# A change to a kernel

A Trainium2 kernel in raw Bass. Each change is traced through the code before it is run; then its result is given, and at the end why.

## The inputs

From the reference program:

~~~python
D_MODEL = 1024
BATCH = 1
SEQ = 128
DEPTH = 1
DEC_BATCH = 1
DEC_SEQ = 512
PAST_LEN = 128
GRID_W = 64
N_HEADS_M = 8
HEAD_DIM_M = 128
D_MLSTM = N_HEADS_M * HEAD_DIM_M
CHUNK = 64
POOL_WINDOWS = (2, 4, 8, 16)
N_POOL_GROUPS = 4
POOL_GROUP_DIM = 128
D_POOL = N_POOL_GROUPS * POOL_GROUP_DIM
N_EXPERT_GROUPS = 4
EXPERTS_PER_GROUP = 4
N_EXPERTS = N_EXPERT_GROUPS * EXPERTS_PER_GROUP
D_EXPERT = 512
TOP_K_IN_GROUP = 2
IN_SPLITS = (D_MLSTM, D_MLSTM, D_MLSTM, D_MLSTM, 4 * N_HEADS_M, D_POOL, D_MODEL, D_MODEL)
D_IN = 4 * D_MLSTM + 4 * N_HEADS_M + D_POOL + 2 * D_MODEL
GATE_OFFSET = 4 * D_MLSTM
EPS = 1e-6
NEG = -1e30
kernel_name = "hybrid_mlstm_pool_hiermoe_diffusion_step"
~~~

The reference program's inputs, by name, type and shape:

~~~text
x_prompt: float32 [1, 128, 1024]
x_sample: float32 [1, 512, 1024]
state_C: float32 [1, 1, 2, 8, 128, 128]
state_n: float32 [1, 1, 2, 8, 128]
state_m: float32 [1, 1, 2, 8]
c: float32 [1, 1024]
c_ctx: float32 [1024]
w_mod: float32 [1, 1024, 6144]
b_mod: float32 [1, 6144]
g_norm1: float32 [1, 1024]
w_in: float32 [1, 1024, 6688]
b_in: float32 [1, 6688]
gn_gain: float32 [1, 1024]
w_pool_grp: float32 [1, 4, 128, 128]
pool_scale: float32 [1, 512]
w_proj_a: float32 [1, 1024, 1024]
w_proj_b: float32 [1, 512, 1024]
w_out: float32 [1, 1024, 1024]
g_norm2: float32 [1, 1024]
w_router_grp: float32 [1, 1024, 4]
b_router_grp: float32 [1, 4]
w_router_exp: float32 [1, 1024, 4, 4]
b_router_exp: float32 [1, 4, 4]
w_exp_gate: float32 [1, 16, 1024, 512]
w_exp_up: float32 [1, 16, 1024, 512]
w_exp_down: float32 [1, 16, 512, 1024]
g_final: float32 [1024]
~~~

## The kernel

This version passes the check below. Parts that the changes do not touch are left out, as marked.

~~~python
import concourse.bass as bass
from concourse import mybir
from contextlib import ExitStack
import numpy as np
F32 = mybir.dt.float32
F32R = mybir.dt.float32r
I32 = mybir.dt.int32
ALU = mybir.AluOpType
ACT = mybir.ActivationFunctionType
AX = mybir.AxisListType.X
P = 128
D = 1024
KT = D // P
TC, TL = 128, 512
T = TC + TL
NT = T // P
NL = TL // P
HALF = T // 2
H = 8
# ... lines 20 to 27 left out
CH = 2048
NRAW = 4
EG, EE = 4, 4
NE = EG * EE
DE = 512
FT = DE // P
SLOTS = 128
# ... lines 35 to 37 left out
ERAW, ESPL = 4, 3
# ... lines 39 to 44 left out
N_O, N_G, N_B, N_A, N_OUT = 4, 8, 2, 4, 4
# ... lines 46 to 50 left out
AT_O = AT_MOD2 + N_MOD2
AT_G = AT_O + N_O
AT_B = AT_G + N_G
AT_A = AT_B + N_B
AT_OUT = AT_A + N_A
C_ID, C_ONE, C_FWD, C_BWD, C_STRICT, C_IOTA, C_NEGF, C_NEGB = (P * i for i in range(8))
# ... lines 57 to 61 left out
C_END = C_EPS + 1
# ... lines 63 to 65 left out
        self.eng, self.sem, self.base, self.n = eng, sem, 0, 0
    def on(self, ins):
        ins.then_inc(self.sem, 1)
        self.n += 1
    def wait(self):
        self.eng.wait_ge(self.sem, self.base + self.n)
    def do(self, ins):
        self.on(ins)
        self.wait()
    def enter(self, base):
        self.base, self.n = base, 0
def layer_kernel(nc, x_d, c_d, wst_d, wg_d, bg_d, col_d, wpool_d, wr_d, br_d, st_d, m0_d, cst_d,
                 rcnt_d, wexp_d, y_d, so_d, mo_d):
    ctx = ExitStack()
    with ctx:
        base = -(-nc.sbuf_base // 32) * 32
        ctx.enter_context(nc.sbuf_tensor("arena", [P, 207 * 256], F32))
        def at(name, kib, shape, dt=F32):
            return nc.alloc_sbuf_tensor_at(name, shape, dt, offset=base + int(kib * 1024))
        def sem(name):
            return ctx.enter_context(nc.semaphore(name))
        cst = at("cst", 0, [P, C_END])
        ident, ones = cst[:, C_ID:C_ID + P], cst[:, C_ONE:C_ONE + P]
        iota = cst[:, C_IOTA:C_IOTA + P]
        eps = cst[:, C_EPS:C_EPS + 1]
        col = at("col", 4.25, [P, W_END])
        mod = at("mod", 4.875, [P, 48, 2])
        gain = at("gain", 5.25, [P, KT, 2])
# ... lines 94 to 108 left out
        wr = at("wr", 7.25, [P, KT, EG + NE])
        br = at("br", 7.875, [P, EG + NE])
        raw = [at(f"raw{s}", 8 + 8 * s, [P, CH]) for s in range(NRAW)]
        whi = [at(f"whi{s}", 40 + 16 * s, [P, CH], F32R) for s in range(2)]
        wlo = [at(f"wlo{s}", 48 + 16 * s, [P, CH], F32R) for s in range(2)]
        hhi = at("hhi", 72, [P, KT, T], F32R)
        hlo = at("hlo", 92, [P, KT, T], F32R)
        hn = at("hn", 112, [P, KT, T])
# ... lines 117 to 121 left out
        TMP = 182.75
# ... lines 123 to 134 left out
        S = at("S", 51, [P, 20 * P])
# ... lines 136 to 146 left out
        TH = at("TH", 132, [P, 2 * KT, T])
# ... lines 148 to 154 left out
        mgh = at("mgh", 112, [P, KT, T], F32R)
        mgl = at("mgl", TMP, [P, KT, T], F32R)
        xres = at("xres", 132, [P, KT, T])
# ... lines 158 to 164 stand in the diff
        selT = at("selT", 61, [P, 2, T], F32R)
        th = at("th", 66, [P, DE])
        act_ = at("act", 68, [P, DE])
        aTh = at("aTh", 70, [P, FT, SLOTS], F32R)
# ... lines 169 to 173 left out
        tkh = at("tkh", 152, [P, NT, D], F32R)
        tkl = at("tkl", 172, [P, NT, D], F32R)
        wtok = at("wtok", 195, [P, NT, NE])
        rank = at("rank", 195.5, [P, NT, NE + 2])
        RT = 196
        lg = at("lg", RT, [P, NT, EG + NE])
        r5 = at("r5", RT + 0.5, [P, 12, NT])
        goh = at("goh", RT + 1, [P, NT, EG])
        les = at("les", RT + 1.125, [P, NT, EE])
        o1 = at("o1", RT + 1.25, [P, NT, EE])
        o2 = at("o2", RT + 1.375, [P, NT, EE])
# ... lines 185 to 192 stand in the diff
            return ps[:, 2 * (e % 4):2 * (e % 4) + 2, 0:HALF]
        def halves(ap):
            return ap.rearrange("p (a n) -> p a n", a=2)
        def f32(t):
            return t.bitcast(F32)
        d_const, d_x, d_st, d_pool, d_wp, d_xr = (sem(n) for n in (
            "d_const", "d_x", "d_st", "d_pool", "d_wp", "d_xr"))
        raw_full = [sem(f"raw_full{s}") for s in range(NRAW)]
        raw_free = [sem(f"raw_free{s}") for s in range(NRAW)]
        hi_ready = sem("hi_ready")
        blk_ready, blk_free = sem("blk_ready"), sem("blk_free")
        s_csil, s_sq, s_ssq, s_rstd, s_hn, s_hhi, s_hlo = (sem(n) for n in (
            "s_csil", "s_sq", "s_ssq", "s_rstd", "s_hn", "s_hhi", "s_hlo"))
        s_wgh, s_wgl, s_gps, s_gate, s_lsg, s_grow, s_gtok = (sem(n) for n in (
            "s_wgh", "s_wgl", "s_gps", "s_gate", "s_lsg", "s_grow", "s_gtok"))
        s_init, s_mrow, s_modT = sem("s_init"), sem("s_mrow"), sem("s_modT")
        s_pick, s_qst, s_kst, s_m, s_kw, s_sc, s_sev, s_tdg, s_exp, s_p, s_pv, s_nm = (
            sem(n) for n in ("s_pick", "s_qst", "s_kst", "s_m", "s_kw", "s_sc", "s_sev", "s_tdg",
                             "s_exp", "s_p", "s_pv", "s_nm"))
        m_free, qc5_free, qc1_free, pv6_free, pv7_free = (sem(n) for n in (
            "m_free", "qc5_free", "qc1_free", "pv6_free", "pv7_free"))
        s_o, s_hd, s_yh, s_yl = (sem(n) for n in ("s_o", "s_hd", "s_yh", "s_yl"))
        s_pool, s_ybh, s_mg, s_mgh, s_mgl, s_xr = (sem(n) for n in (
            "s_pool", "s_ybh", "s_mg", "s_mgh", "s_mgl", "s_xr"))
        s_sq2, s_ssq2, s_rs2, s_h2, s_lg, s_ex, s_am, s_rk, s_tkp, s_tk, s_tkl, s_cnt = (sem(n) for n in (
            "s_sq2", "s_ssq2", "s_rs2", "s_h2", "s_lg", "s_ex", "s_am", "s_rk", "s_tkp", "s_tk",
            "s_tkl", "s_cnt"))
        e_full = [sem(f"e_full{s}") for s in range(ERAW)]
        e_free = [sem(f"e_free{s}") for s in range(ERAW)]
        e_hi, e_mm = sem("e_hi"), sem("e_mm")
        e_th, e_act, e_sel, e_selp, e_selT, e_cmb, e_add, e_gat, e_aTp = (sem(n) for n in (
            "e_th", "e_act", "e_sel", "e_selp", "e_selT", "e_cmb", "e_add", "e_gat", "e_aTp"))
# ... lines 225 to 230 stand in the diff
        v_head, v_item, a_head = sem("dve_head_steps"), sem("dve_item_steps"), sem("act_loop_steps")
        block = ctx.enter_context(nc.Block())
        E_V, E_G8, E_U, E_O, E_Y, E_TH, E_PL, E_B, E_A, E_OUT, E_END = (
            16, 32, 33, 37, 45, 53, 69, 73, 81, 89, 97)
        CV, CU, CO, CTH, CB, CA, COUT = 8, 12, 14, 18, 26, 28, 32
# ... lines 236 to 239 left out
        def _(sp):
# ... lines 241 to 246 left out
            for s in range(NRAW):
                sp.sem_inc(raw_free[s], 1)
            for s in range(ERAW):
                sp.sem_inc(e_free[s], 1)
# ... lines 251 to 254 left out
            sp.wait_ge(blk_ready, E_OUT)
            for s in range(ERAW):
                if s == ERAW - 1:
                    sp.wait_ge(blk_ready, E_END)
                sp.dma_start(eraw[s][:, :], wexp_d[0, s, :, :]).then_inc(e_full[s], 16)
# ... lines 260 to 273 left out
        @block.gpsimd
        def _(gp):
# ... lines 276 to 281 stand in the diff
            def pick_rows(h):
                for d in range(2):
                    row = cst[0:R16, bass.ds(h + (C_ID + d * H), 1)]
                    gp.tensor_tensor(pick[d][:, :], ones[0:R16, :], row.broadcast_to([R16, P]),
# ... lines 286 to 290 left out
            gp.wait_ge(pv7_free, 1 + 3 * H)
# ... lines 292 to 295 left out
            gp.wait_ge(s_nm, H)
            gp.wait_ge(d_pool, 16)
            for g, w in enumerate(WIN):
# ... lines 299 to 339 left out
                st.do(gp.tensor_tensor(CP[1 - src][:, 0:TC], cs, rcnt[:, g, 0:TC], ALU.mult))
                st.do(gp.tensor_tensor(U[:, g, 0:TC], CP[1 - src][:, 0:TC], U[:, g, 0:TC],
                                       ALU.subtract))
            gp.dma_start(wpool[:, :, :], wpool_d).then_inc(d_wp, 16)
# ... lines 344 to 354 stand in the diff
            act.sem_inc(blk_free, 4)
            st = Steps(act, a_steps)
            def split_hi(slot, use, p):
                act.wait_ge(raw_full[slot], (use + 1) * 16)
                act.activation(whi[p][:, :], raw[slot][:, :], ACT.Copy).then_inc(hi_ready, 1)
            def inv_rms(out, in_, n, sem_):
                st.do(act.activation(out, in_, ACT.Ln, bias=eps, scale=1.0 / n))
                act.activation(out, out, ACT.Exp, scale=-0.5).then_inc(sem_, 1)
            act.wait_ge(d_const, 16 * N_SMALL)
            act.activation(csil[:, :, 2:4], cin[:, :, :], ACT.Tanh, scale=0.5).then_inc(s_csil, 1)
            act.activation(wgh[:, :, :], wgr[:, :, :], ACT.Copy).then_inc(s_wgh, 1)
            act.wait_ge(d_x, 16)
            for k in range(KT):
                act.activation(hn[:, k, :], xT[:, k, :], ACT.Square).then_inc(s_sq, 1)
            act.wait_ge(s_ssq, 1)
# ... lines 370 to 380 left out
            act.activation(halves(gI[:, :]), ps[0:R16, 6:8, 0:HALF], ACT.Identity,
                           bias=bg[0:R16, :]).then_inc(s_gate, 1)
            act.activation(halves(gF[:, :]), ps[32:32 + R16, 6:8, 0:HALF], ACT.Identity,
                           bias=bg[32:32 + R16, :]).then_inc(s_gate, 1)
# ... lines 385 to 388 left out
            with act.Fori(0, N_QK // NRAW) as i:
                for j in range(NRAW):
                    split_hi((j + 1) % NRAW, i + AT_QK // NRAW + (j + 1) // NRAW, (j + 1) % 2)
                    for b in range(2):
                        e = 2 * j + b
                        act.wait_ge(blk_ready, i * 8 + e + 1)
                        act.activation(halves(QK[:, i * 8 + e, :]), pair(e), ACT.Identity,
                                       bias=col[:, bass.ds(i * 8 + e + B_IN, 1)])\
# ... lines 397 to 404 left out
            for v in range(H):
# ... lines 406 to 409 left out
                act.activation(halves(vst[v % 2][:, :]), pair(e), ACT.Identity,
                               bias=col[:, 16 + v:17 + v]).then_inc(blk_free, 1)
# ... lines 412 to 427 left out
            for j in range(N_U):
# ... lines 429 to 431 left out
                for b in range(2):
                    e = E_U + 2 * j + b
                    act.wait_ge(blk_ready, e + 1)
                    act.activation(halves(U[:, 2 * j + b, :]), pair(e), ACT.Identity,
                                   bias=col[:, 24 + 2 * j + b:25 + 2 * j + b]).then_inc(blk_free, 1)
            act.wait_ge(s_gtok, 1)
            def scores_weights(i, hp, last=False):
                h, dg, off = i * 2 + hp, DG[hp], OFF[hp]
                def off_exp(d, j, o, t0, n):
                    act.activation(off[d][:, o:o + n], ps[:, 2 + d, t0:t0 + n], ACT.Exp,
                                   bias=a_tok[:, j + 1, bass.ds(h + d * H, 1)])
# ... lines 443 to 460 left out
                for d in range(2):
                    act.activation(kw[hp][d][:, :], ps[:, 4, 2 * P:3 * P], ACT.Copy,
                                   scale=ws_tok[:, bass.ds(h + d * H, 1)]).then_inc(s_kw, 1)
# ... lines 464 to 466 left out
                if not last:
                    act.activation(kst[:, :], QK[:, h + (H + 1), :], ACT.Copy).then_inc(s_kst, 1)
            def final_state(i, hp):
                h = i * 2 + hp
                act.wait_ge(s_pv, h * 6 + 6)
                act.activation(stC[:, :, h, :], ps[:, 7, 0:2 * V1].rearrange(
                    "p (d n) -> p d n", n=V1), ACT.Copy).then_inc(pv7_free, 1)
            def mod_row(i, hp):
                c1 = AT_MOD2 + 2 * hp + 1
                act.wait_ge(raw_free[c1 % NRAW], i + c1 // NRAW + 2)
                act.activation(mrow[:, :], ps[0:4, 0, 0:2 * P], ACT.Copy).then_inc(s_mrow, 1)
            act.activation(kst[:, :], QK[:, H, :], ACT.Copy).then_inc(s_kst, 1)
# ... lines 479 to 486 left out
                mod_row(i + 1, 0)
            i = H // 2 - 1
# ... lines 489 to 497 stand in the diff
                for b in range(2):
                    e, f = E_O + 2 * j + b, 2 * j + b
                    act.wait_ge(blk_ready, e + 1)
                    act.activation(halves(O[:, f, :]), pair(e), ACT.Tanh, scale=0.5,
                                   bias=col[:, 28 + f:29 + f]).then_inc(blk_free, 1)
# ... lines 503 to 506 left out
            with act.Fori(0, N_G // NRAW) as i:
                for j in range(NRAW):
                    c = AT_G + j + 1
                    split_hi(c % NRAW, i + c // NRAW, (j + 1) % 2)
                    for b in range(2):
                        f = 2 * j + b
                        act.wait_ge(blk_ready, i * 8 + E_TH + f + 1)
                        act.activation(halves(TH[:, i * 8 + f, :]), pair(E_TH + f), ACT.Tanh,
                                       scale=0.5, bias=col[:, bass.ds(i * 8 + 36 + f, 1)])\
                           .then_inc(blk_free, 1)
            for g in range(NG):
                act.wait_ge(blk_ready, E_PL + g + 1)
                act.activation(halves(ybh[:, g, :]), pair(E_PL + g), ACT.Copy,
                               scale=col[:, P_S + g:P_S + g + 1]).then_inc(s_ybh, 1)
            split_hi((AT_B + 1) % NRAW, (AT_B + 1) // NRAW, 1)
            for k in range(KT):
                act.activation(hhi[:, k, :], Y[:, k, :], ACT.Copy, scale=half_gn[:, k:k + 1])\
                   .then_inc(s_yh, 1)
# ... lines 525 to 538 stand in the diff
            def expert_hi(c, n=0, used=True):
                act.wait_ge(e_full[c % ERAW], (n * (ECH // ERAW) + c // ERAW + 1) * 16)
                if used:
# ... lines 542 to 561 stand in the diff
                               ps[:, 4 + 2 * a:6 + 2 * a, :], ACT.Copy).then_inc(e_xgh, 1)
            def tanh_gate(x, n):
                act.wait_ge(e_mm, n * ECH + 4 * x + 4)
                act.activation(th[:, :], ps[:, 0, :], ACT.Tanh, scale=0.5).then_inc(e_th, 1)
            def act_hi(x, n):
                act.wait_ge(e_aTp, n * 2 + x + 1)
                act.activation(aTh[:, :, :].rearrange("p f n -> p (f n)"), ps[:, 0, :],
                               ACT.Copy).then_inc(e_aTh, 1)
            def out_hi(x, n):
# ... lines 571 to 573 left out
                act.activation(yh[:, x, :].rearrange("p (a n) -> p a n", a=2), ps[:, 2:4, :],
                               ACT.Copy, scale=wslot[:, x:x + 1]).then_inc(e_yh, 1)
# ... lines 576 to 613 left out
        def _(dve):
            st = Steps(dve, v_steps)
            def split_lo(slot, p, ci):
                dve.wait_ge(hi_ready, ci + 1)
                dve.tensor_tensor(wlo[p][:, :], raw[slot][:, :], f32(whi[p][:, :]), ALU.subtract)\
                   .then_inc(raw_free[slot], 1)
            def by(ap, shape):
                return ap.broadcast_to(shape)
# ... lines 622 to 648 left out
            def modulate(dst, src, k, shift):
                return [dve.tensor_scalar(dst[:, k, a:b], src[:, k, a:b], gain[:, k, c:c + 1],
                                          mod[:, shift + k, c:c + 1], ALU.mult, ALU.add)
                        for c, a, b in ((0, 0, TC), (1, TC, T))]
# ... lines 653 to 720 left out
            def products(i, hp):
                h, dg, off = i * 2 + hp, DG[hp], OFF[hp]
                dve.wait_ge(s_sev, h * 5 + 5)
                for d in range(2):
# ... lines 725 to 728 left out
                    ins = dve.tensor_tensor(diag, diag, S[:, :].rearrange(
# ... lines 730 to 733 left out
                    for j in (range(0, 3), range(1, 4))[d]:
                        o = (OFF_F, OFF_B)[d][j - d]
                        t0, n = ((j + 1) * P, (3 - j) * P) if d == 0 else (0, j * P)
                        ins = dve.tensor_tensor(off[d][:, o:o + n], off[d][:, o:o + n],
# ... lines 738 to 760 left out
            def outputs(i, hp, last=False):
# ... lines 762 to 778 left out
                if not last:
                    dve.tensor_copy(qst[:, :], QK[:, h + 1, TC:T]).then_inc(s_qst, 1)
                assert hs.n == HEAD_STEPS, hs.n
            dve.tensor_copy(qst[:, :], QK[:, 0, TC:T]).then_inc(s_qst, 1)
# ... lines 783 to 791 left out
            i = H // 2 - 1
            exponents(i, 1)
            numerators(i, 0)
            products(i, 1)
# ... lines 796 to 804 stand in the diff
            for t in range(NT):
                hv = Vt[:, t, :, 0:DH]
                st.do(dve.tensor_tensor(tmp, hv, hv, ALU.mult))
                ins = dve.tensor_reduce(hss[:, t, :], tmp, AX, ALU.add)
                if t < NT - 1:
                    st.do(ins)
                else:
                    ins.then_inc(s_hd, 1)
# ... lines 813 to 820 left out
            for k in range(KT):
                e = E_Y + k
                dve.wait_ge(blk_free, 4 + E_Y)
                dve.wait_ge(blk_ready, e + 1)
# ... lines 825 to 832 left out
            for g in range(NG):
                dve.wait_ge(s_ybh, g + 1)
                dve.scalar_tensor_tensor(halves(ybl[:, g, :]), pair(E_PL + g),
                                         col[:, P_S + g:P_S + g + 1], halves(f32(ybh[:, g, :])),
                                         ALU.mult, ALU.subtract).then_inc(blk_free, 1)
            split_lo((AT_B + 1) % NRAW, 1, CB + 1)
            for k in range(KT):
                dve.wait_ge(s_yh, k + 1)
                dve.scalar_tensor_tensor(hlo[:, k, :], Y[:, k, :], half_gn[:, k:k + 1],
                                         f32(hhi[:, k, :]), ALU.mult, ALU.subtract).then_inc(s_yl, 1)
                e = E_B + k
                dve.wait_ge(blk_ready, e + 1)
# ... lines 845 to 851 left out
            for k in range(KT):
                e = E_A + k
                dve.wait_ge(blk_free, 4 + E_B + k + 1)
                dve.wait_ge(blk_ready, e + 1)
                dve.scalar_tensor_tensor(halves(TH[:, KT + k, :]), halves(TH[:, KT + k, :]), 1.0,
                                         pair(e), ALU.add, ALU.mult).then_inc(blk_free, 1)
                dve.wait_ge(blk_free, 4 + e + 1)
                dve.tensor_tensor(TH[:, k, :], TH[:, k, :], TH[:, KT + k, :], ALU.add)\
# ... lines 860 to 870 stand in the diff
                e = E_OUT + k
                dve.wait_ge(blk_ready, e + 1)
                pa, pb = ps[:, 2 * (e % 4), :], ps[:, 2 * (e % 4) + 1, :]
                for j, (c, src, a, b) in enumerate(((0, pa[:, 0:TC], 0, TC),
# ... lines 875 to 879 left out
                dve.sem_inc(blk_free, 1)
                dve.sem_inc(s_xr, 1)
                if k in (0, 2):
                    ci = COUT + 2 + k // 2
                    split_lo((AT_OUT + 2 + k // 2) % NRAW, ci % 2, ci)
            def expert_lo(c, n=0):
                dve.wait_ge(e_hi, n * ECH + c + 1)
                dve.tensor_tensor(elo[c % ESPL][:, :], eraw[c % ERAW][:, :],
                                  f32(ehi[c % ESPL][:, :]), ALU.subtract)\
                   .then_inc(e_free[c % ERAW], 1)
# ... lines 890 to 903 stand in the diff
            def first_max(out, vals, mx):
                st.do(dve.tensor_tensor(t5[:, :, :], vals, over(mx, 4), ALU.is_equal))
                wt = cst[:, C_WT:C_WT + 4 * NT].rearrange("p (t n) -> p t n", n=4)
# ... lines 907 to 914 stand in the diff
            dve.tensor_tensor(t4[:, :, :], gl, over(gm, EG), ALU.subtract).then_inc(s_ex, 1)
            first_max(goh[:, :, :], gl, gm)
            le = lg[:, :, EG:].rearrange("p t (g e) -> p t g e", g=EG)
            st.do(dve.tensor_tensor(t16[:, :, :, :], le, by(goh[:, :, :].unsqueeze(3),
# ... lines 919 to 925 left out
            st.do(dve.tensor_reduce(v2, les[:, :, :], AX, ALU.max))
            dve.tensor_tensor(ed, v2, v1, ALU.subtract).then_inc(s_ex, 1)
            first_max(o2[:, :, :], les[:, :, :], v2)
# ... lines 929 to 938 stand in the diff
            st.do(dve.tensor_scalar(wa, wa, 0.5, None, ALU.mult))
            st.do(dve.tensor_tensor(wb, wa, ed, ALU.mult))
            st.on(dve.tensor_tensor(o1[:, :, :], o1[:, :, :], over(wa, EE), ALU.mult))
            st.do(dve.tensor_tensor(o2[:, :, :], o2[:, :, :], over(wb, EE), ALU.mult))
            st.do(dve.tensor_tensor(o1[:, :, :], o1[:, :, :], o2[:, :, :], ALU.add))
# ... lines 944 to 972 stand in the diff
                          for x in (xgh, xgl))
                dve.tensor_tensor(lo, ps[:, 4 + 2 * a:6 + 2 * a, :], f32(hi), ALU.subtract)\
                   .then_inc(e_xgl, 1)
# ... lines 976 to 991 left out
            def act_lo(x, n):
                dve.wait_ge(e_aTh, n * 2 + x + 1)
                dve.tensor_tensor(aTl[:, :, :].rearrange("p f n -> p (f n)"), ps[:, 0, :],
                                  f32(aTh[:, :, :]).rearrange("p f n -> p (f n)"),
                                  ALU.subtract).then_inc(e_aTl, 1)
            def out_lo(x, n):
                dve.wait_ge(e_yh, n * 2 + 3 + x)
                dve.scalar_tensor_tensor(yl[:, x, :].rearrange("p (a n) -> p a n", a=2),
# ... lines 1000 to 1006 stand in the diff
            rounds = dve.value_load(rounds_i[0:1, 0:1], min_val=1, max_val=ROUNDS)
            with dve.Fori(0, rounds) as r:
# ... lines 1009 to 1042 left out
            for k in range(KT):
                dve.scalar_tensor_tensor(yout[:, k, :], xres[:, k, :], col[:, G_F + k:G_F + k + 1],
                                         rs2[:, :], ALU.mult, ALU.mult).then_inc(s_yo, 1)
        @block.tensor
        def _(pe):
            def mm(out, lhsT, rhs, start, stop):
                return nc.tensor.matmul(out, lhsT, rhs, start=start, stop=stop)
            def three(groups, lh, ll, rh, rl, start, stop):
                for l, r, a, b in ((lh, rh, start, False), (lh, rl, False, False),
                                   (ll, rh, False, stop)):
                    for out, cut in groups:
                        last = mm(out, l, cut(r), a, b)
# ... lines 1055 to 1074 stand in the diff
                    last = mm(out, csil[:, k, 2 - 2 * c2:6 - 2 * c2],
# ... lines 1076 to 1081 stand in the diff
                q = c // 2
# ... lines 1083 to 1094 stand in the diff
                                           ident[0:4, 0:4])
            last.then_inc(s_modT, 1)
            pe.wait_ge(s_wgl, 1)
# ... lines 1098 to 1107 left out
            def v_rows(v, e):
# ... lines 1109 to 1114 left out
                last.then_inc(blk_ready, 1)
# ... lines 1116 to 1164 left out
            def values(i, hp, last=False):
# ... lines 1166 to 1184 left out
                for b in range(2):
                    ins = mm(ps[:, 5, 4 * b:4 * b + 4], mrow[:, b * P:(b + 1) * P], ident[0:4, 0:4],
# ... lines 1187 to 1205 left out
                for d in range(2):
                    ins = mm(ps[:, 7, d * V1:(d + 1) * V1], kw[hp][d][:, :], Vt[:, 0, h, :],
# ... lines 1208 to 1233 left out
            for k in range(H):
# ... lines 1235 to 1241 left out
                last.then_inc(blk_ready, 1)
# ... lines 1243 to 1247 left out
            for g in range(NG):
# ... lines 1249 to 1253 left out
                last.then_inc(blk_ready, 1)
            pe.wait_ge(blk_free, 4 + E_B)
            for j in range(N_B):
                dense(AT_B + j, j % 2, E_B + 4 * j, rh=ybh, rl=ybl, kt=NG)
# ... lines 1258 to 1279 stand in the diff
                for k in range(KT):
# ... lines 1281 to 1297 stand in the diff
                    for t in range(NT):
                        for src in (tkh, tkl):
                            last = mm(out, src[:, t, k * P:(k + 1) * P], sel[:, t, :],
# ... lines 1301 to 1318 left out
            def chunk(c, n):
                pe.wait_ge(e_free[c % ERAW], n * (ECH // ERAW) + c // ERAW + 2)
# ... lines 1321 to 1326 stand in the diff
                        last = three([(ps[:, c // 2, :], lambda w, k=k: w[:, k * DE:(k + 1) * DE])],
                                     xgh[:, kk, x * SLOTS:(x + 1) * SLOTS],
                                     xgl[:, kk, x * SLOTS:(x + 1) * SLOTS], hi, lo,
# ... lines 1330 to 1348 left out
            pe.wait_ge(s_tkl, NT)
            pe.wait_ge(e_sel, 1)
            gather()
            pe.wait_ge(s_cnt, 1)
            rounds = pe.value_load(rounds_i[0:1, 0:1], min_val=1, max_val=ROUNDS)
# ... lines 1354 to 1360 stand in the diff
                        combine(n * KT, k)
                    inner_T(0, n)
# ... lines 1363 to 1378 left out
                    pe.wait_ge(e_sel, n + 2)
# ... lines 1380 to 1383 left out
                    down(1, n)
            pe.wait_ge(e_xgl, rounds * (NPAIR * 2) + 2)
# ... lines 1386 to 1397 stand in the diff
    c[:, C_ID:C_ID + P] = r == q
    c[:, C_ONE:C_ONE + P] = 1
    c[:, C_STRICT:C_STRICT + P] = r < q
# ... lines 1401 to 1416 left out
def _layout(i):
# ... lines 1418 to 1441 left out
    wr = np.concatenate([i["w_router_grp"][0], i["w_router_exp"][0].reshape(D, NE)], 1)
    br = np.concatenate([i["b_router_grp"][0], i["b_router_exp"][0].reshape(NE)])
    st = np.concatenate([i["state_C"][0, 0], i["state_n"][0, 0][..., None]], -1)
# ... lines 1445 to 1450 left out
    cst, rcnt = _constants()
# ... lines 1452 to 1468 left out
    for name, shape in _OUTS:
# ... lines 1470 to 1478 left out
~~~

## The check

Each version is built for the chip and then run in the instruction-level simulator with its race detector on. The run must end, and the outputs must be finite and agree with the reference within bounds. A version can fail by a data race, a semaphore race, a deadlock, NaN or inf, wrong values, a read of memory that it has not written, or a refusal by the build. The simulator fills memory that was never written with NaN and refuses most reads of bytes that still belong to an earlier tile.

## Change 1, to the kernel above

~~~diff
--- before.py
+++ after.py
@@ -158,7 +158,7 @@
         n2 = at("n2", 152, [P, KT, T])
         h2 = at("h2", 112, [P, KT, T])
         rs2 = at("rs2", 192.5, [P, T])
-        eraw = [at(f"eraw{s}", o, [P, CH]) for s, o in enumerate((72, 80, 88, 199))]
+        eraw = [at(f"eraw{s}", o, [P, CH]) for s, o in enumerate((72, 80, 88, 199.25))]
         ehi = [at(f"ehi{s}", 8 + 16 * s, [P, CH], F32R) for s in range(ESPL)]
         elo = [at(f"elo{s}", 16 + 16 * s, [P, CH], F32R) for s in range(ESPL)]
         sel = at("sel", 56, [P, NT, 2 * SLOTS], F32R)
@@ -185,8 +185,10 @@
         t4 = at("t4", RT + 1.5, [P, NT, EE])
         t5 = at("t5", RT + 1.625, [P, NT, EE])
         t16 = at("t16", RT + 1.75, [P, NT, EG, EE])
-        am = at("am", RT + 2.25, [P, NT, NE])
-        thr = at("thr", RT + 2.75, [P, 8])
+        am = at("am", RT + 2.25, [P, NT + 1, NE])
+        thr = at("thr", RT + 2.625, [P, 8])
+        cum = at("cum", RT + 2.65625, [P, NT + 1, NE])
+        lgT = at("lgT", 52, [EG + NE, T])
         yout = at("yout", 152, [P, KT, T])
         ps = ctx.enter_context(nc.psum_tensor("ps", [P, 8, 512], F32))
         def pair(e):
@@ -225,6 +227,8 @@
         e_xgh, e_xgl, e_aTh, e_aTl, e_yh, e_yl = (sem(n) for n in (
             "e_xgh", "e_xgl", "e_aTh", "e_aTl", "e_yh", "e_yl"))
         s_round = sem("s_round")
+        s_hn2, s_sum, s_lgp, s_lgT, s_sumf, s_sum1 = (sem(n) for n in (
+            "s_hn2", "s_sum", "s_lgp", "s_lgT", "s_sumf", "s_sum1"))
         s_sqf, s_ssf, s_rsf, s_out = sem("s_sqf"), sem("s_ssf"), sem("s_rsf"), sem("s_out")
         s_yo, s_sto = sem("s_yo"), sem("s_sto")
         a_steps, v_steps, g_steps = sem("act_steps"), sem("dve_steps"), sem("pool_steps")
@@ -276,6 +280,15 @@
             st = Steps(gp, g_steps)
             gp.memset(gOne[:, :], 1.0).then_inc(s_init, 1)
             gp.memset(Vt[:, :, :, DH:V1], 1.0).then_inc(s_init, 1)
+            def sum_squares(sq, done):
+                gp.wait_ge(done[0], 1)
+                for k in range(1, KT):
+                    gp.wait_ge(done[0], k + 1)
+                    if k > 1:
+                        gp.wait_ge(done[1], k - 1)
+                    gp.tensor_tensor(sq[:, 0, :], sq[:, 0, :], sq[:, k, :], ALU.add)\
+                      .then_inc(done[1], 1)
+            sum_squares(hn, (s_sq, s_sum1))
             gp.wait_ge(s_gtok, 1)
             gp.dma_start(stC[:, :, :, :], st_d).then_inc(d_st, 16)
             gp.wait_ge(blk_ready, E_O)
@@ -344,11 +357,13 @@
             gp.sem_inc(s_pool, 1)
             gp.wait_ge(s_mgl, KT)
             gp.dma_start(xres[:, :, :], x_d).then_inc(d_xr, 16)
+            sum_squares(n2, (s_sq2, s_sum))
             gp.wait_ge(s_rs2, 1)
             for x in range(2):
                 gp.memset(f32(yh[:, x, :]), 0.0).then_inc(e_yh, 1)
                 gp.memset(f32(yl[:, x, :]), 0.0).then_inc(e_yl, 1)
             gp.memset(f32(selT[:, :, :]), 0.0).then_inc(e_selT, 1)
+            sum_squares(h2, (s_sqf, s_sumf))
         @block.scalar
         def _(act):
             act.dma_start(xT[:, :, :], x_d).then_inc(d_x, 16)
@@ -489,9 +504,10 @@
             scores_weights(i, 1, last=True)
             final_state(i, 0)
             mod_row(i, 1)
+            act.wait_ge(s_p, H)
+            split_hi(AT_O % NRAW, AT_O // NRAW, 0)
             final_state(i, 1)
             act.wait_ge(s_nm, H)
-            split_hi(AT_O % NRAW, AT_O // NRAW, 0)
             for j in range(N_O):
                 c = AT_O + j + 1
                 split_hi(c % NRAW, c // NRAW, (j + 1) % 2)
@@ -525,14 +541,18 @@
             done = [E_B + 4, E_B + 8] + [E_A + 2 * j + 2 for j in range(6)]
             for j in range(N_A + N_OUT):
                 c = AT_A + j
-                act.wait_ge(blk_ready, done[j])
-                split_hi(c % NRAW, c // NRAW, j % 2)
-                if 2 <= j < 2 + N_A:
-                    if j == 2:
-                        act.wait_ge(s_yl, KT)
-                    for k in (2 * j - 4, 2 * j - 3):
-                        act.wait_ge(s_mg, k + 1)
-                        act.activation(mgh[:, k, :], TH[:, k, :], ACT.Copy).then_inc(s_mgh, 1)
+                if j == 2:
+                    act.wait_ge(s_yl, KT)
+                ks = range(max(2 * j - 4, 0), 2 * j - 2) if j < 2 + N_A else ()
+                if j < 1 + N_A:
+                    act.wait_ge(blk_ready, done[j])
+                    split_hi(c % NRAW, c // NRAW, j % 2)
+                for k in ks:
+                    act.wait_ge(s_mg, k + 1)
+                    act.activation(mgh[:, k, :], TH[:, k, :], ACT.Copy).then_inc(s_mgh, 1)
+                if j >= 1 + N_A:
+                    act.wait_ge(blk_ready, done[j])
+                    split_hi(c % NRAW, c // NRAW, j % 2)
             for k in range(KT):
                 act.wait_ge(s_xr, k + 1)
                 act.activation(n2[:, k, :], xres[:, k, :], ACT.Square).then_inc(s_sq2, 1)
@@ -542,20 +562,32 @@
                     act.wait_ge(e_mm, n * ECH + c - ESPL + 1)
                 act.activation(ehi[c % ESPL][:, :], eraw[c % ERAW][:, :], ACT.Copy)\
                    .then_inc(e_hi, 1)
-            act.wait_ge(blk_ready, E_END)
-            for c in range(ESPL):
-                expert_hi(c, used=False)
             act.wait_ge(s_ssq2, 1)
             inv_rms(halves(rs2[:, :]), ps[:, 0:2, 0:HALF], D, s_rs2)
+            for k in range(KT):
+                act.wait_ge(s_hn2, k + 1)
+                for c, a, b in ((0, 0, TC), (1, TC, T)):
+                    ins = act.activation(h2[:, k, a:b], h2[:, k, a:b], ACT.Identity,
+                                         bias=mod[:, 24 + k, c:c + 1], scale=gain[:, k, c:c + 1])
+                ins.then_inc(s_h2, 1)
+            act.wait_ge(s_lgp, 1)
+            act.activation(halves(lgT[:, :]), ps[0:EG + NE, 2:4, 0:HALF], ACT.Copy)\
+               .then_inc(s_lgT, 1)
+            def token_hi(t):
+                act.wait_ge(s_tkp, t + 1)
+                act.activation(tkh[:, t, :].rearrange("p (a n) -> p a n", a=2),
+                               ps[:, 4 + 2 * (t % 2):6 + 2 * (t % 2), :], ACT.Copy)\
+                   .then_inc(s_tk, 1)
+            for t in range(2):
+                token_hi(t)
             act.wait_ge(s_ex, 1)
             act.activation(t4[:, :, :], t4[:, :, :], ACT.Exp).then_inc(s_lg, 1)
             act.wait_ge(s_ex, 2)
             act.activation(r5[:, 4, :], r5[:, 4, :], ACT.Exp).then_inc(s_lg, 1)
-            for t in range(NT):
-                act.wait_ge(s_tkp, t + 1)
-                act.activation(tkh[:, t, :].rearrange("p (a n) -> p a n", a=2),
-                               ps[:, 4 + 2 * (t % 2):6 + 2 * (t % 2), :], ACT.Copy)\
-                   .then_inc(s_tk, 1)
+            for t in range(2, NT):
+                token_hi(t)
+            for c in range(ESPL):
+                expert_hi(c, used=False)
             def tokens_hi(a, count):
                 act.wait_ge(e_gat, count)
                 act.activation(xgh[:, 4 * a:4 * a + 4, :].rearrange("p (b k) n -> p b (k n)", b=2),
@@ -796,9 +828,9 @@
             outputs(i, 0)
             dve.wait_ge(s_nm, H - 1)
             numerators(i, 1)
+            split_lo(AT_O % NRAW, 0, CO)
             outputs(i, 1, last=True)
             dve.wait_ge(s_nm, H)
-            split_lo(AT_O % NRAW, 0, CO)
             split_lo((AT_O + 1) % NRAW, 1, CO + 1)
             tmp = Y[:, 0:2, :].rearrange("p a n -> p (a n)")[:, 0:H * DH].rearrange(
                 "p (h n) -> p h n", n=DH)
@@ -860,11 +892,14 @@
                    .then_inc(s_mg, 1)
                 if k % 2 == 1:
                     ci = CA + 2 + k // 2
-                    split_lo((AT_A + 2 + k // 2) % NRAW, ci % 2, ci)
+                    if k < KT - 1:
+                        split_lo((AT_A + 2 + k // 2) % NRAW, ci % 2, ci)
                     for kk in (k - 1, k):
                         dve.wait_ge(s_mgh, kk + 1)
                         dve.tensor_tensor(mgl[:, kk, :], TH[:, kk, :], f32(mgh[:, kk, :]),
                                           ALU.subtract).then_inc(s_mgl, 1)
+                    if k == KT - 1:
+                        split_lo((AT_A + 2 + k // 2) % NRAW, ci % 2, ci)
             dve.wait_ge(d_xr, 16)
             st.wait()
             for k in range(KT):
@@ -890,14 +925,24 @@
             st.do(dve.scalar_tensor_tensor(gain[:, :, :], mod[:, 32:40, :], 1.0,
                                            by(col[:, G_2:G_2 + KT].unsqueeze(2), [P, KT, 2]),
                                            ALU.add, ALU.mult))
-            for c in range(ESPL):
-                expert_lo(c)
+            st.on(dve.memset(am[:, NT, :], 0.0))
+            st.on(dve.memset(cum[:, 0, :], 0.0))
             dve.wait_ge(s_rs2, 1)
             for k in range(KT):
-                st.do(dve.tensor_tensor(h2[:, k, :], xres[:, k, :], rs2[:, :], ALU.mult))
-                ctx_part, lat_part = modulate(h2, h2, k, 24)
-                st.on(ctx_part)
-                lat_part.then_inc(s_h2, 1)
+                dve.tensor_tensor(h2[:, k, :], xres[:, k, :], rs2[:, :], ALU.mult).then_inc(s_hn2, 1)
+            def token_lo(t):
+                dve.wait_ge(s_tk, t + 1)
+                dve.tensor_tensor(tkl[:, t, :].rearrange("p (a n) -> p a n", a=2),
+                                  ps[:, 4 + 2 * (t % 2):6 + 2 * (t % 2), :],
+                                  f32(tkh[:, t, :]).rearrange("p (a n) -> p a n", a=2),
+                                  ALU.subtract).then_inc(s_tkl, 1)
+            def choose(q):
+                at_ = slice(0, 2) if q is None else bass.ds(q * 2 + 2, 2)
+                shape = [P, NT, 2, SLOTS]
+                dve.tensor_tensor(sel[:, :, :].rearrange("p t (x n) -> p t x n", x=2),
+                                  by(iota.unsqueeze(1).unsqueeze(1), shape),
+                                  by(rank[:, :, at_].unsqueeze(3), shape), ALU.is_equal)\
+                   .then_inc(e_sel, 1)
             gm, se, v1, v2, ed, pw, wa, wb = (r5[:, i, :] for i in range(8))
             def over(ap, n):
                 return by(ap.unsqueeze(2), [P, NT, n])
@@ -907,8 +952,10 @@
                 st.do(dve.tensor_tensor(t5[:, :, :], t5[:, :, :], wt, ALU.mult))
                 st.do(dve.tensor_reduce(r5[:, 8, :], t5[:, :, :], AX, ALU.max))
                 st.do(dve.tensor_tensor(out, t5[:, :, :], over(r5[:, 8, :], 4), ALU.is_equal))
+            for t in range(2):
+                token_lo(t)
             dve.wait_ge(s_rk, 1)
-            st.do(dve.tensor_tensor(lg[:, :, :], ps[:, 2, 0:NT * (EG + NE)].rearrange(
+            st.do(dve.tensor_tensor(lg[:, :, :], ps[:, 0, 0:NT * (EG + NE)].rearrange(
                 "p (t n) -> p t n", t=NT), by(br[:, :].unsqueeze(1), [P, NT, EG + NE]), ALU.add))
             gl = lg[:, :, 0:EG]
             st.do(dve.tensor_reduce(gm, gl, AX, ALU.max))
@@ -929,10 +976,14 @@
             st.on(dve.tensor_tensor(t5[:, :, :], o1[:, :, :], o2[:, :, :], ALU.add))
             dve.wait_ge(s_lg, 2)
             st.wait()
-            am4 = am[:, :, :].rearrange("p t (g e) -> p t g e", g=EG)
+            am4 = am[:, 0:NT, :].rearrange("p t (g e) -> p t g e", g=EG)
             gb = by(goh[:, :, :].unsqueeze(3), [P, NT, EG, EE])
             dve.tensor_tensor(am4, by(t5[:, :, :].unsqueeze(2), [P, NT, EG, EE]), gb, ALU.mult)\
                .then_inc(s_am, 1)
+            dve.wait_ge(s_am, 1)
+            for t in range(NT):
+                st.do(dve.tensor_tensor(cum[:, t + 1, :], cum[:, t, :], am[:, t, :], ALU.add))
+            dve.sem_inc(s_am, 1)
             st.do(dve.tensor_reduce(se, t4[:, :, :], AX, ALU.add))
             st.do(dve.scalar_tensor_tensor(pw, ed, 1.0, se, ALU.add, ALU.mult))
             st.do(dve.reciprocal(wa, pw))
@@ -944,29 +995,22 @@
             st.do(dve.tensor_tensor(wtok[:, :, :].rearrange("p t (g e) -> p t g e", g=EG),
                                     by(o1[:, :, :].unsqueeze(2), [P, NT, EG, EE]), gb, ALU.mult))
             dve.wait_ge(s_rk, 2)
-            rk = ps[:, 3, 0:NT * NE].rearrange("p (t n) -> p t n", t=NT)
-            st.do(dve.scalar_tensor_tensor(rank[:, :, 0:NE], rk, 1.0, am[:, :, :], ALU.add, ALU.mult))
+            rk = ps[:, 1, 0:NT * NE].rearrange("p (t n) -> p t n", t=NT)
+            st.do(dve.scalar_tensor_tensor(rank[:, :, 0:NE], rk, 1.0, am[:, 0:NT, :], ALU.add,
+                                            ALU.mult))
             st.do(dve.tensor_scalar(rank[:, :, 0:NE], rank[:, :, 0:NE], -1.0, None, ALU.add))
             st.do(dve.tensor_scalar(rank[:, :, NE:NE + 2], rank[:, :, 0:2], -float(SLOTS), None,
                                     ALU.add))
-            st.do(dve.tensor_reduce(thr[:, 5:6], ps[:, 3, NT * NE:NT * NE + NE], AX, ALU.max))
+            st.do(dve.tensor_reduce(thr[:, 5:6], ps[:, 1, NT * NE:NT * NE + NE], AX, ALU.max))
             st.do(dve.tensor_scalar(thr[:, 0:5], cst[:, C_THR:C_THR + ROUNDS], thr[:, 5:6], None,
                                     ALU.is_lt))
             st.do(dve.tensor_reduce(thr[:, 6:7], thr[:, 0:5], AX, ALU.add))
             dve.tensor_copy(rounds_i[0:1, 0:1], thr[0:1, 6:7]).then_inc(s_cnt, 1)
-            for t in range(NT):
-                dve.wait_ge(s_tk, t + 1)
-                dve.tensor_tensor(tkl[:, t, :].rearrange("p (a n) -> p a n", a=2),
-                                  ps[:, 4 + 2 * (t % 2):6 + 2 * (t % 2), :],
-                                  f32(tkh[:, t, :]).rearrange("p (a n) -> p a n", a=2),
-                                  ALU.subtract).then_inc(s_tkl, 1)
-            def choose(q):
-                at_ = slice(0, 2) if q is None else bass.ds(q * 2 + 2, 2)
-                shape = [P, NT, 2, SLOTS]
-                dve.tensor_tensor(sel[:, :, :].rearrange("p t (x n) -> p t x n", x=2),
-                                  by(iota.unsqueeze(1).unsqueeze(1), shape),
-                                  by(rank[:, :, at_].unsqueeze(3), shape), ALU.is_equal)\
-                   .then_inc(e_sel, 1)
+            choose(None)
+            for t in range(2, NT):
+                token_lo(t)
+            for c in range(ESPL):
+                expert_lo(c)
             def tokens_lo(a, count):
                 dve.wait_ge(e_xgh, count)
                 hi, lo = (x[:, 4 * a:4 * a + 4, :].rearrange("p (b k) n -> p b (k n)", b=2)
@@ -1000,7 +1044,6 @@
                                          ps[:, 2:4, :], wslot[:, x:x + 1],
                                          f32(yh[:, x, :]).rearrange("p (a n) -> p a n", a=2),
                                          ALU.mult, ALU.subtract).then_inc(e_yl, 1)
-            choose(None)
             for a in range(2):
                 tokens_lo(a, a + 1)
             dve.wait_ge(s_cnt, 1)
@@ -1055,20 +1098,23 @@
                 return last
             def cut_half(a):
                 return lambda r: r[:, a * HALF:(a + 1) * HALF]
-            def block_out(e, wh, wl, kt, at_w, rh, rl):
+            def block_out(e, wh, wl, kt, at_w, rh, rl, ready=None):
                 groups = [(pair(e)[:, a, :], cut_half(a)) for a in range(2)]
                 for k in range(kt):
+                    if ready is not None:
+                        pe.wait_ge(ready, k + 1)
                     o = at_w + k * P
                     last = three(groups, wh[:, o:o + P], wl[:, o:o + P], rh[:, k, :], rl[:, k, :],
                                  k == 0, k == kt - 1)
                 return last
             def chunk_split(slot, use):
                 pe.wait_ge(raw_free[slot], use + 2)
-            def dense(c, p, e0, i=0, rh=hhi, rl=hlo, kt=KT, per_i=0, between=None):
+            def dense(c, p, e0, i=0, rh=hhi, rl=hlo, kt=KT, per_i=0, ready=None):
                 chunk_split(c % NRAW, i + c // NRAW)
                 for b in range(CH // (kt * P)):
                     pe.wait_ge(blk_free, i * per_i + e0 + b + 1)
-                    block_out(e0 + b, whi[p], wlo[p], kt, b * kt * P, rh, rl).then_inc(blk_ready, 1)
+                    block_out(e0 + b, whi[p], wlo[p], kt, b * kt * P, rh, rl,
+                              ready if b == 0 else None).then_inc(blk_ready, 1)
             def mod_chunk(slot, use, out, c2):
                 pe.wait_ge(raw_full[slot], (use + 1) * 16)
                 for k in range(KT):
@@ -1076,6 +1122,11 @@
                               raw[slot][:, k * 2 * P:(k + 1) * 2 * P],
                               k == 0 and c2 == 0, k == KT - 1 and c2 == 1)
                 last.then_inc(raw_free[slot], 1)
+            def square_sums(sq, summed, done):
+                pe.wait_ge(summed, KT - 1)
+                for a in range(2):
+                    last = mm(ps[:, a, 0:HALF], ones, sq[:, 0, a * HALF:(a + 1) * HALF], True, True)
+                last.then_inc(done, 1)
             pe.wait_ge(d_const, 16 * N_SMALL)
             pe.wait_ge(s_csil, 4)
             for c in range(N_MOD1):
@@ -1083,12 +1134,7 @@
                 mod_chunk(c % NRAW, c // NRAW, ps[0:4, 2 + q // 2, (q % 2) * 2 * P:
                                                   (q % 2 + 1) * 2 * P], c % 2)
                 if c == N_MOD1 // 2 - 1:
-                    for k in range(KT):
-                        pe.wait_ge(s_sq, k + 1)
-                        for a in range(2):
-                            last = mm(ps[:, a, 0:HALF], ones, hn[:, k, a * HALF:(a + 1) * HALF],
-                                      k == 0, k == KT - 1)
-                    last.then_inc(s_ssq, 1)
+                    square_sums(hn, s_sum1, s_ssq)
             for b in range(8):
                 pe.wait_ge(s_mrow, b // 4 + 1)
                 last = nc.tensor.transpose(ps[:, 4, 4 * b:4 * b + 4], mrow1[:, b * P:(b + 1) * P],
@@ -1258,22 +1304,17 @@
             pe.wait_ge(s_yl, KT)
             for j in range(N_A):
                 dense(AT_A + j, j % 2, E_A + 2 * j)
-            pe.wait_ge(s_mgl, KT)
             for j in range(N_OUT):
-                dense(AT_OUT + j, j % 2, E_OUT + 2 * j, rh=mgh, rl=mgl)
+                dense(AT_OUT + j, j % 2, E_OUT + 2 * j, rh=mgh, rl=mgl,
+                      ready=s_mgl if j == 0 else None)
             pe.wait_ge(blk_free, 4 + E_END)
-            for k in range(KT):
-                pe.wait_ge(s_sq2, k + 1)
+            square_sums(n2, s_sum, s_ssq2)
+            for k in range(KT):
+                pe.wait_ge(s_h2, k + 1)
                 for a in range(2):
-                    last = mm(ps[:, a, 0:HALF], ones, n2[:, k, a * HALF:(a + 1) * HALF],
-                              k == 0, k == KT - 1)
-            last.then_inc(s_ssq2, 1)
-            pe.wait_ge(s_h2, KT)
-            for t in range(NT):
-                for k in range(KT):
-                    last = mm(ps[:, 2, t * (EG + NE):(t + 1) * (EG + NE)],
-                              h2[:, k, t * P:(t + 1) * P], wr[:, k, :], k == 0, k == KT - 1)
-            last.then_inc(s_rk, 1)
+                    last = mm(ps[0:EG + NE, 2 + a, 0:HALF], wr[:, k, :],
+                              h2[:, k, a * HALF:(a + 1) * HALF], k == 0, k == KT - 1)
+            last.then_inc(s_lgp, 1)
             def token_major(t):
                 if t >= 2:
                     pe.wait_ge(s_tkl, t - 1)
@@ -1281,17 +1322,20 @@
                     last = nc.tensor.transpose(ps[:, 4 + 2 * (t % 2) + k // 4, (k % 4) * P:
                                                   (k % 4 + 1) * P], h2[:, k, t * P:(t + 1) * P], ident)
                 last.then_inc(s_tkp, 1)
-            for t in range(2):
+            token_major(0)
+            pe.wait_ge(s_rs2, 1)
+            pe.wait_ge(s_lgT, 1)
+            n = EG + NE
+            for t in range(NT):
+                last = nc.tensor.transpose(ps[:, 0, t * n:(t + 1) * n], lgT[:, t * P:(t + 1) * P],
+                                           ident[0:n, 0:n])
+            last.then_inc(s_rk, 1)
+            for t in range(1, NT):
                 token_major(t)
-            pe.wait_ge(s_am, 1)
-            for t in range(NT + 1):
-                out = ps[:, 3, t * NE:(t + 1) * NE]
-                for u in range(min(t + 1, NT)):
-                    last = mm(out, ones if u < t else cst[:, C_STRICT:C_STRICT + P], am[:, u, :],
-                              u == 0, u == min(t, NT - 1))
-            last.then_inc(s_rk, 1)
-            for t in range(2, NT):
-                token_major(t)
+            pe.wait_ge(s_am, 2)
+            out = ps[:, 1, 0:(NT + 1) * NE].rearrange("p (t n) -> p t n", n=NE)
+            mm(out, cst[:, C_STRICT:C_STRICT + P], am[:, :, :], True, False)
+            mm(out, ones, cum[:, :, :], False, True).then_inc(s_rk, 1)
             def gather():
                 for k in range(KT):
                     out = ps[:, 4 + k // 2, (k % 2) * 2 * SLOTS:(k % 2 + 1) * 2 * SLOTS]
@@ -1321,6 +1365,8 @@
                 return ehi[c % ESPL], elo[c % ESPL]
             def gate_up(x, n):
                 for c in range(4):
+                    if x == 0 and c < 2:
+                        pe.wait_ge(e_xgl, n * 2 + c + 1)
                     hi, lo = chunk(4 * x + c, n)
                     for k in range(4):
                         kk = (c % 2) * 4 + k
@@ -1354,7 +1400,6 @@
             with pe.Fori(0, rounds) as r:
                 with pe.Fori(0, NPAIR) as q:
                     n = r * NPAIR + q
-                    pe.wait_ge(e_xgl, n * 2 + 2)
                     gate_up(0, n)
                     outputs_split(n)
                     for k in range(4):
@@ -1386,12 +1431,7 @@
             outputs_split(rounds * NPAIR)
             for k in range(KT):
                 combine(rounds * (NPAIR * KT), k)
-            for k in range(KT):
-                pe.wait_ge(s_sqf, k + 1)
-                for a in range(2):
-                    last = mm(ps[:, a, 0:HALF], ones, h2[:, k, a * HALF:(a + 1) * HALF],
-                              k == 0, k == KT - 1)
-            last.then_inc(s_ssf, 1)
+            square_sums(h2, s_sumf, s_ssf)
 def _constants():
     c = np.zeros((P, C_END), np.float32)
     r, q = np.arange(P)[:, None], np.arange(P)[None, :]
~~~

### Trace

1. Hunks in order.
 - Addresses: `eraw[3]` moves from 199 to 199.25 KiB. `am` grows to 6 rows, `thr` moves, and `cum` and `lgT` are new.
 - Semaphores: `s_hn2, s_sum, s_lgp, s_lgT, s_sumf, s_sum1` are new.
 - Pool: `sum_squares` folds 8 squared blocks into block 0 for `hn`, `n2` and `h2`.
 - ACT: `split_hi(AT_O)` moves ahead of `final_state(i, 1)` behind `s_p`. The `mgh` loop is reordered. `h2` modulation, the `lgT` copy and `token_hi` are added, and `expert_hi` moves later.
 - DVE: `split_lo(AT_O)` moves earlier, the last `mgl` pair goes before its split, and `token_lo(0..1)` moves early. `cum` sums are added, `choose(None)` moves ahead of `token_lo(2..4)`, and `expert_lo` moves later.
 - PE: `ready` in `dense`, `square_sums`, logits in banks 2 and 3, their transposes in bank 0, `token_major` order, ranks in bank 1, finer `e_xgl` waits.

2. Addresses.
 - `am` is 6*16*4 = 384 B, 198.25 to 198.625. `thr` is 32 B, to 198.65625. `cum` is 384 B, to 199.03125, below 199.25. `t16` ends at 196+1.75+0.3125 = 198.0625. There is no overlap.
 - `eraw[3]` ends at 207.25 KiB = 212224 B past `base`. The arena is 207*256*4 = 211968 B, so it is passed by 256 B. The Trainium skill gives about 208 KiB usable, 212992 B, which leaves 768 B for `base`. The value of `nc.sbuf_base` and the address check of the builder are not printed, so this stays a small risk.
 - `lgT` is 2560 B at 52 to 54.5, inside `wlo[0]` and `elo[2]` (48 to 56). ACT writes it after `s_lgp`, and PE reaches that point only after `pe.wait_ge(blk_free, 4 + E_END)`, so the dense readers are done. `expert_lo(2)` comes after DVE's `s_rk` waits, so the transposes have read `lgT`. Closed.

3. Pool sums, KT = 8. k=1 waits for done[0] >= 2 and increments done[1] to 1. k=2 waits for done[1] >= 1. k=7 waits for >= 6 and gives 7. PE waits for `KT - 1` = 7. Each in-place add waits for its predecessor, as the skill asks of successive Pool instructions where cores may differ. SBUF operands are legal for Pool. `tkh` lies over `n2`, but ACT writes it after `s_tkp`, which PE gives after reading the sum. Closed.

4. `split_hi(AT_O)` writes `whi[0]`, 40 to 48 KiB, after `s_p >= H`, before the wait for the last `s_pv`. Could PE still read that area? The tensors placed there and the increments of `s_p` are in left-out lines. `wlo[0]` crosses `S` (51 to 61); the printed reader of `S` is `products`, which precedes the moved `split_lo`. This stays open.

5. `mgh` loop. `ks` is empty for j=0 and 1, then (0,1), (2,3), (4,5), (6,7) for j=2 to 5. At j=5 the copies precede the split. DVE at k=7 does `mgl` 6 and 7 first, then the split for j=5, so the order matches. At k=5 DVE splits j=4, which ACT has split before its own copies 4 and 5. PE's first OUT chunk needs that split and then `s_mgl` k+1 block by block. Does ACT's j=6 block? `done[6]` = E_A+10 follows that chunk, which needs `s_mgl` = 8, given at k=7. No cycle here.

6. `h2` path. DVE multiplies and gives `s_hn2`. ACT scales with `gain` and `mod`, both from DVE instructions before `s_hn2` (the gain one is `st.do`). ACT then gives `s_h2`, and PE accumulates `ps[0:20, 2 + a, 0:320]`, one group per bank, 1280 B in a 2 KiB bank. ACT copies to `lgT`. PE waits for `s_rs2` before writing bank 0, so ACT's read of the sums is over. The 5 transposes fill 100 columns with a 20x20 identity. Closed.

7. The token handshake, NT = 5. PE now runs:
 `token_major(0)`, the logit transposes with `last.then_inc(s_rk, 1)`, then `for t in range(1, NT): token_major(t)`, then `pe.wait_ge(s_am, 2)` and the rank matmuls, whose last gives the second `s_rk`.
 Inside `token_major`: `if t >= 2: pe.wait_ge(s_tkl, t - 1)`. So t=1 has no wait, t=2 needs `s_tkl` 1, t=3 needs 2, and t=4 needs 3.

8. DVE's side. `for t in range(2): token_lo(t)` brings `s_tkl` to 2. Can it? `token_lo(1)` needs `s_tk` 2, so ACT's `token_hi(1)`, so `s_tkp` 2, given by `token_major(1)`, which needs nothing from DVE. Then `dve.wait_ge(s_rk, 1)` passes, since PE gave it before t=1. PE's t=2 and t=3 pass with `s_tkl` = 2.

9. PE's t=4 needs `s_tkl` >= 3. Where is the third increment? `token_lo` is the only printed incrementer, and its third call is in `for t in range(2, NT): token_lo(t)`, which stands after `choose(None)`. Above that, in DVE's own stream, stands `dve.wait_ge(s_rk, 2)`. The second `s_rk` comes from `mm(out, ones, cum...)`, which PE issues after the whole loop to t=4.
 Could a left-out line call `token_lo` earlier? It is defined by this change, and left-out lines (919 to 925) are unchanged, so none can.

10. Cycle: PE holds at `s_tkl` 3 with the value 2. DVE advances through the router to `s_am` 2 (ACT serves both `s_ex` waits after `token_hi(1)`) and holds at `s_rk` 2 with the value 1. ACT then does `token_hi(2)` and `token_hi(3)`, and holds in `token_hi(4)` at `s_tkp` 5 with the value 4. Each engine runs its queue in order, so no schedule frees them. The old code kept `token_major(2..4)` after the rank matmuls, so DVE reached its copies.

11. The other places.
 - Ranks: the row for t is strict times `am[t]` plus ones times the sum of am[0..t-1]. Row 5 has zero `am` and the full `cum`, giving the totals. The values agree with the old loop, and 96 columns fit bank 1.
 - `s_am` is raised to 2 after the `cum` steps were waited on.
 - `gate_up` waits `e_xgl` n*2+c+1 for c=0 and 1, which cover the low and high four blocks read by those chunks.
 - The final `square_sums(h2, s_sumf, s_ssf)` has its Pool partner.

12. Weighing. The mutual wait of `s_tkl` 3 and `s_rk` 2 is certain on every schedule. The 256 B past the arena and the early write of `whi[0]` would be met earlier but rest on unseen lines. The forecast is a hang in the router stage: PE before the transpose of token tile 4, DVE before the rank evacuation.

Verdict before the run: it deadlocks (chance of passing: 3 in 100).

### Result

The version deadlocked.

~~~text
DeadlockException: Deadlock detected!
simulate(): machine quiescent with 47 timeline(s) still parked — deadlock:
  core 0 I-1471: parked on SemWait { wait: SyncWait { sync_type: semaphore, id: 169, ant_name: Some("s_tkp"), wait_mode: sem_ge_imm, wait_value: Some(5), wait_reg: None }, receive_overhead_ns: 8 }
  core 0 I-244: parked on SemWait { wait: SyncWait { sync_type: semaphore, id: 172, ant_name: Some("s_cnt"), wait_mode: sem_ge_imm, wait_value: Some(1), wait_reg: None }, receive_overhead_ns: 0 }
  core 0 I-2711: parked on SemWait { wait: SyncWait { sync_type: semaphore, id: 168, ant_name: Some("s_rk"), wait_mode: sem_ge_imm, wait_value: Some(2), wait_reg: None }, receive_overhead_ns: 7 }
[cut]
~~~

## Trying a fix

Steps 9 and 10 found this. ACT's `token_hi(4)` is I-1471, at `s_tkp` 5; DVE is I-2711, at `s_rk` 2. PE's `s_tkl` 3 line falls in the cut part; I-244, at `s_cnt` 1, waits downstream. The rank matmuls must precede only `token_major(4)`.

~~~diff
--- before.py
+++ after.py
@@ -1331,5 +1331,5 @@
                                            ident[0:n, 0:n])
             last.then_inc(s_rk, 1)
-            for t in range(1, NT):
+            for t in range(1, NT - 1):
                 token_major(t)
             pe.wait_ge(s_am, 2)
@@ -1337,4 +1337,5 @@
             mm(out, cst[:, C_STRICT:C_STRICT + P], am[:, :, :], True, False)
             mm(out, ones, cum[:, :, :], False, True).then_inc(s_rk, 1)
+            token_major(NT - 1)
             def gather():
                 for k in range(KT):
~~~

Tiles 1 to 3 need at most `s_tkl` 2, which DVE gives before its rank wait. The ranks then raise `s_rk` to 2, DVE reaches `token_lo(2)`, and tile 4 may start. Counts stay 5, and bank 1 is apart from banks 4 to 7. The remaining risk is a fault that the deadlock hid: the expert loop with its finer `e_xgl` waits. That risk weighs less than the closed cycle. Chance of passing: 85 in 100.

The patched version passed the check.

The run confirms that the cycle is gone and that no second fault stood behind it in the simulator; the patched version was not run on a chip. The patch cures the fault and gives up the early transpose for token tile 4 alone. "Must precede only `token_major(4)`" is too narrow: `gather()` waits for `e_sel` 1, which DVE also gives after the ranks.

## Why change 1 failed

The rule comes from the code: a wait must not precede, in its own stream, the increment that its partner needs first. Before the change the rank matmuls stood ahead of the transposes for t=2 to 4, so the ranks needed no freed buffer. A chip would hang too (not run): the semaphores can never reach these values, and the Trainium skill's "Debugging Trainium Hangs" names unsatisfiable waits as a cause.

The trace in hindsight. Steps 7 to 10 decided it, and they hold.

The 256 B past the arena in step 2 recomputes (212224 against 211968). That rested on the value of `nc.sbuf_base` and the address check of the builder, which are not printed, and the early `whi[0]` write of step 4 on left-out lines; both stand in the patched version, so in the simulator neither fails the check. Step 5's reordered `mgh` loop likewise passes there.

To carry over. When a change moves producers ahead of a handshake on one engine, count how many times the consumer has freed the two buffers before its wait for the increment that the moved work now precedes; here two frees allow tiles up to t=3 only.
